# A change to a kernel

A Trainium2 kernel in raw Bass. Each change is traced through the code before it is run; then its result is given, and at the end why.

## The inputs

From the reference program:

~~~python
D_MODEL = 1024
BATCH = 1
SEQ = 1024
DEPTH = 1
N_MEM = 256
HEAD_DIM = 64
MIX_WIDTH = D_MODEL
NSA_HEADS = (MIX_WIDTH // 2) // HEAD_DIM
NSA_KV_GROUPS = 2
NSA_HPG = NSA_HEADS // NSA_KV_GROUPS
NSA_WIDTH = NSA_HEADS * HEAD_DIM
NSA_KV_WIDTH = NSA_KV_GROUPS * HEAD_DIM
CMP_BLOCK = 32
CMP_STRIDE = 16
CMP_HIDDEN = 2 * HEAD_DIM
SEL_BLOCK = 64
SEL_TOPK = 8
WINDOW = 512
Q_BLOCK = 128
RET_HEADS = (MIX_WIDTH - NSA_WIDTH) // HEAD_DIM
RET_WIDTH = RET_HEADS * HEAD_DIM
RET_CHUNK = 128
ROPE_BASE = 10000.0
PROJ_WIDTH = NSA_WIDTH + 6 * NSA_KV_WIDTH + 3 * NSA_HEADS + 4 * RET_WIDTH
PROJ_SPLIT_POINTS = (NSA_WIDTH, NSA_WIDTH + 6 * NSA_KV_WIDTH,
                     NSA_WIDTH + 6 * NSA_KV_WIDTH + 3 * NSA_HEADS)
MEM_HEADS = 4
MEM_WIDTH = MEM_HEADS * HEAD_DIM
N_GROUPS = 4
EXPERTS_PER_GROUP = 8
N_EXPERTS = N_GROUPS * EXPERTS_PER_GROUP
TOP_K_IN_GROUP = 2
EXPERT_FF = D_MODEL // 4
MOE_BLOCK = 128
EPS = 1e-6
NEG_INF = -1e30
FORCE_SCORE = 1e9
~~~

The reference program's inputs, by name, type and shape:

~~~text
x: float32 [1, 1024, 1024]
mem: float32 [1, 256, 1024]
mix_norm: float32 [1, 1024]
w_in: float32 [1, 1024, 3352]
nsa_q_norm: float32 [1, 64]
nsa_kcmp_norm: float32 [1, 64]
nsa_ksel_norm: float32 [1, 64]
nsa_kwin_norm: float32 [1, 64]
cmp_pos_k: float32 [1, 32, 64]
cmp_pos_v: float32 [1, 32, 64]
cmp_k_w1: float32 [1, 2048, 128]
cmp_k_w2: float32 [1, 128, 64]
cmp_v_w1: float32 [1, 2048, 128]
cmp_v_w2: float32 [1, 128, 64]
nsa_out_norm: float32 [1, 512]
ret_out_norm: float32 [1, 512]
w_out: float32 [1, 1024, 1024]
mem_x_norm: float32 [1, 1024]
mem_kv_norm: float32 [1, 1024]
mem_wq: float32 [1, 1024, 256]
mem_wkv: float32 [1, 1024, 512]
mem_q_norm: float32 [1, 64]
mem_k_norm: float32 [1, 64]
mem_wo: float32 [1, 256, 1024]
ffn_norm: float32 [1, 1024]
router_group_w: float32 [1, 1024, 4]
router_group_b: float32 [1, 4]
router_expert_w: float32 [1, 4, 1024, 8]
router_expert_b: float32 [1, 4, 8]
exp_w_gate: float32 [1, 32, 1024, 256]
exp_w_up: float32 [1, 32, 1024, 256]
exp_w_down: float32 [1, 32, 256, 1024]
~~~

## The kernel

This version passes the check below. Parts that the changes do not touch are left out, as marked.

~~~python
from contextlib import ExitStack
import numpy as np
import concourse.bass as bass
from concourse import mybir
F32 = mybir.dt.float32
F32R = mybir.dt.float32r
BF16 = mybir.dt.bfloat16
I32 = mybir.dt.int32
ALU = mybir.AluOpType
ACT = mybir.ActivationFunctionType
AX = mybir.AxisListType
P = 128
D = 1024
S = 1024
KT = D // P
NT = S // P
# ... lines 17 to 29 left out
EG = 8
# ... lines 31 to 36 left out
STEPS = 3
ROUNDS = NE // SLOTS - 1
BASE = 4 + STEPS * ROUNDS
# ... lines 40 to 48 left out
    at, places = 0, {}
# ... lines 50 to 54 left out
MIDDLE, NMIDDLE = pack([("causal", 128), ("window", 128), ("cbias", 512), ("cmask", 64), ("impa", 128), ("impb", 128),
                        ("selm", 16), ("esel", 1024)])
LATE, NLATE = pack([("before", 128), ("ones", 128), ("iota", 128), ("thr", 16), ("tie", 32), ("free", 32), ("first", 32), ("left", 32), ("nth", 32), ("sevens", 3), ("settle", 2 * TURNS_MAX), ("pref8", 8),
# ... lines 58 to 77 left out
def keep_warm(nc, m, bank, n, moving=None):
    for _ in range(n):
        nc.tensor.matmul(bank, m.c("ident"), (moving or m.early)[:, 0:512], start=True, stop=True)
# ... lines 81 to 94 left out
def phase_project(nc, m, io):
    with ExitStack() as st:
        sem = phase_semaphores(nc, m)
        sb = lambda n, s, d=F32: st.enter_context(nc.sbuf_tensor(n, s, d))
        ps = lambda n: st.enter_context(nc.psum_tensor(n, [P, 512], F32))
        part = lambda at, n: m.arena[:, at:at + n]
        ring = [part(k * PIECE, PIECE) for k in range(HELD)]
        at = HELD * PIECE
# ... lines 103 to 180 left out
        with nc.Block() as block:
            @block.sync
            def _(sp):
# ... lines 184 to 235 left out
                def bring_next_stage():
# ... lines 237 to 239 left out
                    first = MIDDLE["causal"][0]
                    sp.dma_start(m.causal0, io["middle"][:, first:first + P]).then_inc(m.causal0_in, 16)
# ... lines 242 to 421 left out
            def _(pool):
# ... lines 423 to 467 left out
                def last_sum(p, c):
                    to, first, second = [place(p, c, n) for n in ("t4", "b21", "t2")]
                    pool.wait_ge(piece_in[first % HELD], 16 * arrivals[first])
# ... lines 471 to 474 left out
                    tt(piece(to), piece(first), piece(second), ALU.subtract).then_inc(s["sum4"], 1)
                def copy_values(p, c, to, first):
                    pool.wait_ge(s["tail"], 5 * (NCHUNKS * p + c + 1))
                    pool.wait_ge(s["head"], 3 * (NCHUNKS * p + c + 1))
                    nc.gpsimd.tensor_copy(to[:, 2 * p * P:2 * (p + 1) * P].rearrange("p (t n) -> p t n", t=2),
                                          raw[:, c, :, first:first + 128]).then_inc(s["copied"], 1)
# ... lines 481 to 508 left out
            def _(dve):
                tt, ts, red, stt = (nc.vector.tensor_tensor, nc.vector.tensor_scalar, nc.vector.tensor_reduce,
# ... lines 511 to 516 left out
                def sum_of(p, c, k):
                    name, x_, y_ = (("t3", "b22", "t1"), ("t1", "t1", "b11"), ("t2", "b22", "t1"))[k]
                    to, first, second = [place(p, c, n) for n in (name, x_, y_)]
                    for n in {0: (first, second), 1: (second,)}.get(k, ()):
# ... lines 521 to 526 left out
                    tt(piece(to), piece(first), piece(second), ALU.subtract).then_inc(s["sums"], 1)
# ... lines 528 to 538 left out
                def with_first(p, c):
# ... lines 540 to 543 left out
                    stt(to, region["b"][:, 0:h], xr[p % 2][:, 0:1], to, ALU.mult, ALU.add).then_inc(s["tail"], 1)
                def lower_right(p, c):
# ... lines 546 to 549 left out
                    stt(left, region["b"][:, 0:h], xr[p % 2][:, 1:2], left, ALU.mult, ALU.add).then_inc(s["tail"], 1)
                    dve.wait_ge(s["tail"], 5 * q + 2)
                    stt(right, region["d"][:, 0:h], xr[p % 2][:, 1:2], left, ALU.mult, ALU.add).then_inc(s["tail"], 1)
                def lower_left(p, c):
# ... lines 554 to 557 left out
                    stt(left, region["f"][:, 0:h], xr[p % 2][:, 1:2], left, ALU.mult, ALU.add).then_inc(s["tail"], 1)
                def upper_right(p, c):
# ... lines 560 to 562 left out
                    stt(to, region["d"][:, 0:h], xr[p % 2][:, 0:1], to, ALU.mult, ALU.add).then_inc(s["tail"], 1)
# ... lines 564 to 631 left out
                def mean_k(p, c, first, at_):
                    n = slice(at_, at_ + 4)
                    v = raw[:, c, :, first:first + 128]
# ... lines 635 to 640 left out
                def norm_k(p, b, c, first, at_):
# ... lines 642 to 644 left out
                    for dup in range(2):
                        tt(kd[:, b, :, :, dup, :], raw[:, c, :, first:first + 128].rearrange("p t (g d) -> p t g d", g=NG),
# ... lines 647 to 725 left out
            def _(pe):
                def plain():
                    blocks = ((A11, A12, "a"), (S3, A22, "d"), (A11, A12, "b"), (S3, A22, None))
                    for n, (first, second, to) in enumerate(blocks):
                        right = n // 2
                        out = (region[to] if to else inn[0])[:, 0:halves[0]]
                        for half, left in enumerate((first, second)):
# ... lines 733 to 931 left out
def phase_attend(nc, m, io):
    T = 2
    units = list(attention_units())
    before = list(m.taken)
    m.taken.clear()
    with ExitStack() as st:
# ... lines 938 to 1028 left out
        def chosen_at(slot, lag):
            k = choice_at(slot, lag)
            return chosen.index(CHOICE[k]) if k is not None and CHOICE[k] in chosen else None
        with nc.Block() as block:
            @block.sync
            def _(sp):
# ... lines 1035 to 1073 left out
                sp.dma_start(m.first[:, 0, :], ocv[0]).then_inc(m.first_in, 16)
                sp.dma_start(m.first[:, 1, :], io["x"][0:P, :]).then_inc(m.first_in, 16)
# ... lines 1076 to 1080 left out
            def _(pe):
                def scores(u):
# ... lines 1083 to 1098 left out
                    for first, last_, at in score_parts(n):
                        put = lambda a, b: dst[:, at + a - first:at + b - first]
                        marks = []
                        if not branch and i >= m.first_sel:
                            marks.append((first, last_, m.notselT[:, i - m.first_sel, g, :], m.eselb[:, first:last_]))
                        if branch and i >= 4 and first == 0:
# ... lines 1105 to 1107 left out
                        keys = kT[:, g, k0 * P + first:k0 * P + last_]
                        nc.tensor.matmul(put(first, last_), qhi[p % 2][:, h, :], keys, start=True, stop=False)
                        last = nc.tensor.matmul(put(first, last_), qlo[p % 2][:, h, :], keys,
# ... lines 1111 to 1225 left out
                    for a in range(4):
                        last = nc.tensor.matmul(K1[:, a * P:(a + 1) * P], cpT[k % 2][:, a, :],
                                                m.vc[:, a // 2].rearrange("p a d -> p (a d)"), start=True, stop=True)
                    last.then_inc(c["outed"], 1)
                def importance(k):
                    if k + 1 < NT:
                        pe.wait_ge(c["below"], k + 2)
                    for a in range(4):
                        last = nc.tensor.matmul(K0[:, a // 2 * NSEL:(a // 2 + 1) * NSEL], cpT[k % 2][:, a, :],
                                                m.c("selm"), start=a % 2 == 0, stop=a % 2 == 1)
                    last.then_inc(c["imped"], 1)
                def turn_unchosen(n):
                    pe.wait_ge(c["notsel"], n + 1)
                    for g in range(NG):
                        last = nc.tensor.transpose(K0[0:NSEL, g * P:(g + 1) * P], notsel[:, g, :], m.c("ident"))
                    last.then_inc(c["nturned"], 1)
# ... lines 1242 to 1247 stand in the diff
                    if 0 <= j < PACKS and b % 2 == 0:
                        for k in range(b, min(b + 2, blocks_of[j])):
                            values(j, k)
                    j = pack_at(u, BACK)
                    if j is not None:
                        back(j)
                    if 2 <= u < 6:
                        turn_memory(u - 2)
                    if u == 3:
                        second_layer()
                    if u == 6:
                        turn_compressed()
                    if 7 <= u < 11:
# ... lines 1261 to 1267 stand in the diff
                        compressed_scores(k)
                    k = choice_at(u, 9)
                    if k is not None:
                        compressed_values(k)
                    if chosen_at(u, 9) is not None:
                        importance(choice_at(u, 9))
# ... lines 1274 to 1282 stand in the diff
                for j, (k, n) in enumerate(pieces[u]):
                    f = first_piece[u] + j
                    if f % 2 == parity:
                        eng.wait_ge(s["turned"], f + 1)
                        if at == 1:
                            eng.wait_ge(m.ret_out, 16 * PAIRS)
                        if at >= 2:
                            eng.wait_ge(s["valued"], first_block[at - 1])
                        copy(place(at, k, n)[:, :, h, :],
                             tp[f % 2][:, 0:n * P].rearrange("p (k q) -> p k q", k=n)).then_inc(sem_, 1)
            @block.scalar
            def _(act):
                def softmax(u):
                    p, i, h, branch, _, n = units[u]
                    act.wait_ge(s["nmax"], u + 1)
                    if u >= 2:
                        act.wait_ge(s["turned"], first_piece[u - 1])
# ... lines 1300 to 1348 left out
                for u in range(SLOTS_USED):
                    n = chosen_at(u, 13)
                    if n is not None:
                        act.wait_ge(c["nturned"], n + 1)
                        act.wait_ge(c["cleared"], 1)
                        nc.scalar.activation(m.notselT[0:NSEL, chosen[n] - m.first_sel],
                                             K0[0:NSEL, 0:NG * P].rearrange("p (g q) -> p g q", g=NG),
                                             ACT.Copy).then_inc(c["nevac"], 1)
                    if 2 <= u < U + 2:
                        evacuate(act, lambda o, a: nc.scalar.activation(o, a, ACT.Copy), u - 2, 0, s["evac0"])
                    if u < U:
                        softmax(u)
                    j = pack_at(u, TAKE)
                    if j is not None:
                        take(j)
                    if u == 0:
                        gate(1)
                    if u in (4, 5):
                        squares_of_memory(u - 4)
                    if u == 7:
# ... lines 1369 to 1375 stand in the diff
                        act.wait_ge(c["below"], k + 1)
                        nc.scalar.activation(csc[k % 2], csc[k % 2], ACT.Exp).then_inc(c["expd"], 1)
                    k = choice_at(u, 7)
                    if k is not None:
                        act.wait_ge(c["pturned"], k + 1)
                        if k >= 2:
                            act.wait_ge(c["outed"], k - 1)
                            done = len([1 for q in CHOICE[:k - 1] if q >= m.first_sel])
                            if done:
                                act.wait_ge(c["imped"], done)
                        nc.scalar.activation(cpT[k % 2], K1.rearrange("p (k q) -> p k q", k=4),
                                             ACT.Copy).then_inc(c["pevac"], 1)
                    k = choice_at(u, 10)
                    if k is not None:
                        act.wait_ge(c["outed"], k + 1)
                        nc.scalar.activation(gcmp[CHOICE[k]], K1, ACT.Copy).then_inc(c["kept"], 1)
            @block.gpsimd
# ... lines 1393 to 1448 left out
            def _(dve):
# ... lines 1450 to 1586 left out
                for u in range(SLOTS_USED):
# ... lines 1588 to 1619 left out
                    n = chosen_at(u, 10)
# ... lines 1621 to 1651 left out
def phase_mix(nc, m, io, out):
# ... lines 1653 to 1661 left out
    before = list(m.taken)
    m.taken.clear()
    with ExitStack() as st:
# ... lines 1665 to 1667 left out
        row = lambda t: others[:, t - 1, :] if t else m.row0
        x1 = lambda t: row(t)[:, 0:D]
        root = lambda t: row(t)[:, D:D + 1]
        ps = lambda n, w=512: st.enter_context(nc.psum_tensor(n, [P, w], F32))
        o = [m.first[:, 0, :], sb("xo1", [P, D])[:]]
# ... lines 1673 to 1714 left out
        with nc.Block() as block:
            @block.sync
            def _(sp):
# ... lines 1718 to 1728 left out
                sp.dma_start(m.late[:], io["late"]).then_inc(s["late_in"], 16)
# ... lines 1730 to 1732 left out
                for step in range(1, len(steps)):
# ... lines 1734 to 1746 left out
                    if 0 <= t < NT:
# ... lines 1748 to 1750 left out
                        sp.dma_start(rv[t], row(t)).then_inc(s["kept"], 16)
# ... lines 1752 to 1758 left out
            def _(pe):
# ... lines 1760 to 1852 left out
                keep_warm(nc, m, sc[:, 0:512], 3)
# ... lines 1854 to 1920 left out
            def _(pool):
# ... lines 1922 to 1927 left out
                for k, (to, first, second) in enumerate((("t3", "b22", "b12"), ("t1", "b12", "b11"), ("t2", "b22", "t1"),
# ... lines 1929 to 1931 left out
                    tt(weight[to], weight[first], weight[second], ALU.subtract).then_inc(s["wsum"], 1)
# ... lines 1933 to 2113 left out
def spread(t):
    n = MAXI - BASE
    return t[:, BASE:BASE + STEPS * n].rearrange("p (o j) -> p o j", j=STEPS)[:, :, 1]
def phase_experts(nc, m, io, out):
    with ExitStack() as st:
        sem = phase_semaphores(nc, m)
        sb = lambda n, s, d=F32: st.enter_context(nc.sbuf_tensor(n, s, d))
        ps = lambda n, w=512: st.enter_context(nc.psum_tensor(n, [P, w], F32))
        idx, to, put = [[sb(f"e{n}{j}", [P, 1], I32) for j in range(k)] for n, k in (("idx", ROWS_RING), ("to", STEPS), ("put", STEPS))]
        mark, omark, ymark, bmark, zero, idle = [
            sb(n, [P, 1], I32) for n in "emark eomark eymark ebmark ezero eidle".split()]
        xg, y = m.xg, m.y
        gs, d = m.gexp, m.dexp
        free = m.early[:, P:]
        hot = m.spare[:, NE * NE:NE * NE + 2 * NT * NE].rearrange("p (k t e) -> p k t e", k=2, t=NT)
        prod = m.spare[:, NE * NE + 2 * NT * NE:].rearrange("p (k t e) -> p k t e", k=2, t=NT)
        diag, less, named = [m.spare[0:NE, k * NE:(k + 1) * NE] for k in range(3)]
        both, rplace = [m.spare[:, 128 + k * 256:128 + (k + 1) * 256].rearrange("p (t e) -> p t e", t=NT) for k in range(2)]
        cmp_ = m.spare[:, 640:640 + 7 * NE].rearrange("p (e j) -> p e j", e=NE)
        cnt, key, rank, item_of, cap, here, more, over, ovst, ones, lane = [
# ... lines 2134 to 2140 stand in the diff
        tok, small = [free[:, k:k + MAXI] for k in (2 * P, 2 * P + MAXI)]
        PART = NT // 2
        flat = lambda t: t.rearrange("p k t -> p (k t)")
        xT = m.kmT[:].rearrange("p a b n -> p (a b n)").rearrange("p (k q) -> p k q", k=KT)
        sg, h = m.vm[:, 0, :], m.vm[:, 1, :]
        hT = free[:, 0:2 * P].rearrange("p (k q) -> p k q", k=2)
        whot = sb("ewh", [P, 2 * NT, 4, MAXI], BF16)
        ihot = whot[:].rearrange("p n j i -> p (n j i)")[:, 0:2 * NT * 2 * MAXI].rearrange("p (n a i) -> p n a i", a=2, i=MAXI)
        lhot = ihot.rearrange("p n a i -> p (n a i)")[:, 0:NT * 8].rearrange("p (t a i) -> p t a i", a=2, i=4)
        gw, rec = [sb("e" + n, [P, NT]) for n in ("gw", "rec")]
        wts, left = [free[:, at:at + 2 * NT].rearrange("p (k t) -> p k t", k=2) for at in (450, 450 + 2 * NT)]
        part = [sb(f"epart{j}", [P, 2, NT], BF16) for j in range(4)]
        maps = free[:, 2 * P:2 * P + 4 * MAXI].rearrange("p (a i) -> p a i", a=4)
        wrow = sb("ewrow", [P, 4 + STEPS * TURNS_MAX])
        versus = m.hits[:].rearrange("p n i -> p (n i)")[:, 0:(MAXI - BASE) * NE].rearrange("p (a b) -> p a b", b=NE)
        ends, owner = sb("eends", [P, 3]), sb("eowner", [P, 14])
        own3 = free[:, 530:572].rearrange("p (a b) -> p a b", b=3)
        same = free[:, 572:572 + 3 * (ROUNDS - 1)].rearrange("p (a b) -> p a b", a=3)
        clash = free[:, 600:600 + 2 * (ROUNDS - 1)].rearrange("p (a b) -> p a b", a=2)
        settled = sb("esettled", [P, 2, TURNS_MAX], I32)
        tp = [ps("etp0"), ps("etp1")]
        gu, th = ps("egu"), ps("eth")
# ... lines 2163 to 2166 left out
        s = {n: sem("e_" + n) for n in (
            "idx put copied again turned xT0 xT1 gated silu h hturned hT down0 down y0 y mark omark ymark bmark chain whot weighed cleared to "
            "listed blanked").split()}
        got = [sem(f"e_got{k}") for k in range(ROWS_RING)]
        kept, back = [[sem(f"e_{n}{j}") for j in range(STEPS)] for n in ("kept", "back")]
# ... lines 2172 to 2174 left out
        FIXED = 4 + STEPS * AHEAD
        FIRST = 4 + SLOTS * AHEAD
        def nth(b, j):
            return j if b is None else STEPS * b + FIXED + j
# ... lines 2179 to 2185 left out
        def brought(b, j):
            return turn(b, j, STEPS) - (2 if buf(b, j) == 2 else 1)
        def buf(b, j):
            return place(b, j + 2, STEPS)
        def used(b, j):
            return turn(b, j, STEPS)
        def after(b, j):
            if b is None:
                return (None, j + 1) if j < FIXED - 1 else (0, 0)
            return (b, j + 1) if j < STEPS - 1 else (b + 1, 0)
        def weights(b, j):
            if b is None and j < 4:
                return [j]
            r, q = (0, j) if b is not None else divmod(j - 4, STEPS)
# ... lines 2200 to 2210 left out
        def over_items(eng, body):
            for j in range(FIXED):
                body(None, j)
            eng.wait_ge(s["listed"], 1)
            last = last_of(eng)
            with eng.Fori(0, last + 1) as b:
                for j in range(STEPS):
                    body(b, j)
            return last
        with nc.Block() as block:
            @block.sync
            def _(sp):
# ... lines 2223 to 2249 left out
                with sp.Fori(0, last) as b:
                    load("gated", nth(b, 0) + 1, looped(b + 1, 0), load_gateup)
                    load("down", nth(b, 0), looped(b, 2), load_down)
                    load("gated", nth(b, 1) + 1, looped(b + 1, 1), load_gateup)
                    load("down", nth(b, 0) + 1, looped(b + 1, 0), load_down)
                    load("gated", nth(b, 2) + 1, looped(b + 1, 2), load_gateup)
                    load("down", nth(b, 1) + 1, looped(b + 1, 1), load_down)
                load("down", nth(last, 0), looped(last, 2), load_down)
            @block.gpsimd
            def _(pool):
                def row_of(b, j):
                    return m.rows[:, bass.ds(nth(b, j), 1)]
                def gather(b, j, freed=None):
                    n, k = nth(b, j), place(b, j, ROWS_RING)
# ... lines 2264 to 2276 left out
                def bring(b, j, other=None):
                    n, k = nth(b, j), buf(b, j)
                    if b is not None or j >= STEPS:
                        pool.wait_ge(kept[k], 16 * (used(b, j) - 1) if b is None else 16 * (b + used(0, j) - 1))
                    if other is not None:
                        pool.wait_ge(kept[(k + 1) % STEPS], other)
# ... lines 2283 to 2290 left out
                    nc.gpsimd.tensor_copy(to[k][:], m.again[:, bass.ds(nth(b, j), 1)]).then_inc(s["to"], 1)
# ... lines 2292 to 2297 left out
                def add(b, j):
                    n, k = nth(b, j), buf(b, j)
# ... lines 2300 to 2321 left out
                for n in range(FIXED):
                    ahead = n + ROWS_RING
                    if ahead < FIXED + STEPS:
                        gather(*((None, ahead) if ahead < FIXED else (0, ahead - FIXED)), freed=n)
                    r, q = divmod(n - 3, STEPS)
# ... lines 2327 to 2332 left out
                with pool.Fori(0, last) as b:
                    other = settled_at(1, bass.ds(b + AHEAD, 1))
                    gather(b + 1, 0, freed=nth(b, 0))
                    bring(b, 1, other)
                    add(b, 0)
                    gather(b + 1, 1, freed=nth(b, 1))
# ... lines 2339 to 2341 left out
                    gather(b + 1, 2, freed=nth(b, 2))
# ... lines 2343 to 2345 left out
                gather(last + 1, 0, freed=nth(last, 0))
# ... lines 2347 to 2351 left out
                for j in range(STEPS):
# ... lines 2353 to 2355 left out
                for k in range(ROWS_RING):
                    if k not in [place(0, j, ROWS_RING) for j in range(STEPS)]:
                        pool.wait_ge(got[k], 16 * len(range(k, FIXED, ROWS_RING)))
            @block.tensor
            def _(pe):
# ... lines 2361 to 2369 left out
                def gates(b, j):
                    n = nth(b, j)
                    pe.wait_ge(s["xT0"], 4 * n + 4)
                    pe.wait_ge(s["xT1"], n + 1)
                    for c in range(KT):
# ... lines 2375 to 2379 left out
                        for slot, _, r in lanes(b, j):
                            last = nc.tensor.matmul(gu[r, :], xT[:, c, r], gateup[slot][:, c, :], start=c == 0,
# ... lines 2382 to 2396 left out
                def turn_h(b, j):
                    pe.wait_ge(s["h"], nth(b, j) + 1)
# ... lines 2399 to 2415 left out
                def body(b, j):
                    gates(b, j)
                    if b is None and j == 1:
                        map_rows()
                    turn_x(*after(b, j))
                    if b is None and j:
                        down(None, j - 1, j - 1)
                    elif b is not None and j:
                        down(b, j - 1, nth(b, j - 1))
                    elif b is not None:
                        down(b - 1, 2, nth(b, 0) - 1)
                    turn_h(b, j)
                pe.wait_ge(rs["both"], 1)
                rows = both[:].rearrange("p t e -> p (t e)")
                nc.tensor.matmul(tot[:, 0:256], m.c("ones"), rows, start=True, stop=True).then_inc(rs["counted"], 1)
                nc.tensor.matmul(pp[:, 0:256], m.c("before"), rows, start=True, stop=False)
                for t in range(NT - 1):
                    last = nc.tensor.matmul(pp[:, NE * (t + 1):256], m.c("ones"),
                                            bc(both[:, t, :].unsqueeze(1), [P, NT - 1 - t, NE]),
                                            start=False, stop=t == NT - 2)
                last.then_inc(rs["placed"], 1)
                pe.wait_ge(rs["keyed"], 1)
                nc.tensor.matmul(tot[:, 256:256 + NE], m.c("ones")[0:NE, :], less, start=True,
                                 stop=True).then_inc(rs["ranked"], 1)
                pe.wait_ge(rs["lead"], 3)
                for n in range(NT):
                    last = nc.tensor.matmul(rm[:, 0:8], rhot[:, n, :], lhot[:, n].rearrange("p a i -> p (a i)"),
                                            start=n == 0, stop=n == NT - 1)
                last.then_inc(rs["led"], 1)
                keep_warm(nc, m, gu[:], 3, m.late)
# ... lines 2446 to 2452 stand in the diff
                down(last, 2, nth(last, 2))
            @block.scalar
            def _(act):
                def take_x(b, j):
                    act.wait_ge(s["turned"], 2 * nth(b, j) + 1)
                    for c in range(4):
                        nc.scalar.activation(xT[:, c, :], tp[0][:, c * P:(c + 1) * P], ACT.Copy,
                                             scale=m.gainT[:, c:c + 1]).then_inc(s["xT0"], 1)
                def keep_row(b, j):
                    k = buf(b, j)
                    act.wait_ge(got[place(b, j, ROWS_RING)], 16 * turn(b, j, ROWS_RING))
                    if b is not None:
                        act.wait_ge(kept[k], 16 * (b + used(0, j) - 1))
                    elif j >= STEPS:
                        act.wait_ge(kept[k], 16 * (used(b, j) - 1))
                    nc.scalar.activation(y[k], held(b, j)[:, 0:D], ACT.Copy).then_inc(s["copied"], 1)
                def body(b, j):
                    n = nth(b, j)
                    act.wait_ge(s["gated"], n + 1)
                    nc.scalar.activation(sg[:], gu[:, 0:FF], ACT.Silu, scale=held(b, j)[:, D:D + 1]).then_inc(s["silu"], 1)
                    take_x(*after(b, j))
                    act.wait_ge(s["hturned"], n + 1)
                    nc.scalar.activation(hT, th[:, 0:2 * P].rearrange("p (k q) -> p k q", k=2), ACT.Copy).then_inc(s["hT"], 1)
                    keep_row(*after(b, j))
                act.wait_ge(rs["blank"], 1)
                for rows_ in xg:
                    nc.scalar.activation(rows_, bc(blank[:], [P, ROW]), ACT.Copy).then_inc(s["blanked"], 1)
                act.wait_ge(rs["gs"], 1)
                nc.scalar.activation(gs[:], gs[:], ACT.Exp).then_inc(rs["shares"], 1)
                act.wait_ge(rs["d"], 1)
                nc.scalar.activation(d[:], d[:], ACT.Exp).then_inc(rs["shares"], 1)
                take_x(None, 0)
                keep_row(None, 0)
                over_items(act, body)
            @block.vector
            def _(dve):
                def take_x(b, j):
                    dve.wait_ge(s["turned"], 2 * nth(b, j) + 2)
# ... lines 2491 to 2511 stand in the diff
                            lists()
                    elif j:
                        add_y(buf(b, j - 1), b + brought(0, j - 1), nth(b, j - 1))
                    else:
                        add_y(buf(0, 2), b + brought(0, 2) - 1, nth(b, 0) - 1)
                def add_y(k, uses, n):
                    if uses is None:
                        dve.wait_ge(s["copied"], n + 1)
                    else:
                        dve.wait_ge(back[k], 16 * uses)
                    for half in range(2):
                        c = slice(512 * half, 512 * half + 512)
                        dve.wait_ge(s[("down0", "down")[half]], n + 1)
                        nc.vector.scalar_tensor_tensor(y[k][:, c], yp[half][:], wrow[:, bass.ds(n, 1)], y[k][:, c], ALU.mult,
                                                       ALU.add).then_inc(s[("y0", "y")[half]], 1)
                def token_weights():
                    dve.wait_ge(rs["shares"], 2)
                    done(nc.vector.tensor_reduce(gw[:], m.gexp[:], AX.X, ALU.add))
                    done(nc.vector.reciprocal(gw[:], gw[:]))
                    done(nc.vector.tensor_scalar(rec[:], m.dexp[:], 1.0, None, ALU.add))
                    done(nc.vector.reciprocal(rec[:], rec[:]))
                    done(nc.vector.tensor_tensor(wts[:, 0, :], gw[:], rec[:], ALU.mult))
                    done(nc.vector.tensor_tensor(wts[:, 1, :], wts[:, 0, :], m.dexp[:], ALU.mult))
                    done(nc.vector.tensor_copy(part[0][:], wts))
                    done(nc.vector.tensor_tensor(left, wts, part[0][:], ALU.subtract))
                    done(nc.vector.tensor_copy(part[1][:], left))
                    done(nc.vector.tensor_tensor(left, left, part[1][:], ALU.subtract))
# ... lines 2539 to 2544 stand in the diff
                                                ALU.mult).then_inc(s["whot"], 1)
                def row_weights():
                    dve.wait_ge(s["weighed"], 1)
                    done(nc.vector.tensor_copy(maps, wm[:, 0:4 * MAXI].rearrange("p (a i) -> p a i", a=4)))
                    done(nc.vector.tensor_tensor(maps[:, 0, :], maps[:, 0, :], maps[:, 1, :], ALU.add))
                    done(nc.vector.tensor_tensor(maps[:, 0, :], maps[:, 0, :], maps[:, 2, :], ALU.add))
                    done(nc.vector.tensor_copy(wrow[:, 0:BASE], maps[:, 0, 0:BASE]))
                    done(nc.vector.tensor_copy(spread(wrow), maps[:, 0, BASE:MAXI]))
                    for again, at_, where in ((m.again[:, 4:BASE], m.rows[:, 4:BASE], slice(4, BASE)),
                                              (spread(m.again), spread(m.rows), slice(BASE, MAXI))):
                        nc.vector.scalar_tensor_tensor(again, maps[:, 3, where], float(4 * S), at_, ALU.mult,
                                                       ALU.add).then_inc(s["again"], 1)
                def lists():
                    stt = nc.vector.scalar_tensor_tensor
                    dve.wait_ge(s["whot"], 4)
                    n = MAXI - BASE
# ... lines 2561 to 2563 left out
                    done(ts(m.listed[:, 0:n], m.listed[:, 0:n], float(NE - 1), None, ALU.min))
# ... lines 2565 to 2567 left out
                    done(stt(ends[:], ends[:], -1.0, m.c("sevens"), ALU.mult, ALU.add))
# ... lines 2569 to 2591 left out
                stt = nc.vector.scalar_tensor_tensor
                v, fill, second, side, ovend = m.pair, m.nth, m.second, m.side, m.ovend
                dve.wait_ge(rs["counted"], 1)
                done(red(cnt, tot[:, 0:256].rearrange("p (t e) -> p e t", t=NT), AX.X, ALU.add))
                done(stt(key, cnt, float(NE), m.c("tie"), ALU.mult, ALU.add))
# ... lines 2597 to 2600 left out
                done(stt(key, rank, -1e5, key, ALU.mult, ALU.add))
                def own(row):
                    done(tt(diag, row[0:NE, :], m.c("ident")[0:NE, 0:NE], ALU.mult))
# ... lines 2604 to 2609 left out
                first = lambda t: t.rearrange("p t (g e) -> p t g e", g=4)[:, :, :, 0]
                done(stt(lead, first(pp[:, 0:256].rearrange("p (t e) -> p t e", t=NT)), 1.0, first(both), ALU.add,
                         ALU.mult))
                done(red(at[:, 0, :], lead, AX.X, ALU.add))
                done(ts(row[:, 0, :], at[:, 0, :], -1.0, None, ALU.add))
                tt(rhot[:, 0:NT], bc(m.c("iota").unsqueeze(1), [P, NT, P]),
                   bc(row[:, 0, :].unsqueeze(2), [P, NT, P]), ALU.is_equal).then_inc(rs["lead"], 1)
                tt(lhot[:, :, 0, :], first(both), bc(m.c("place").unsqueeze(2), [P, NT, 4]),
                   ALU.mult).then_inc(rs["lead"], 1)
                tt(lhot[:, :, 1, :], first(both), bc(m.c("tile")[:, 0:NT].unsqueeze(2), [P, NT, 4]),
                   ALU.mult).then_inc(rs["lead"], 1)
                def token_of(n, out_):
                    done(nc.vector.tensor_copy(small[:, 0:n], rm[:, 0:n]))
                    done(stt(tok[:, 0:n], rm[:, n:2 * n], float(P), small[:, 0:n], ALU.mult, ALU.add))
                    done(ts(small[:, 0:n], tok[:, 0:n], 0.0, float(NONE + 1), ALU.is_equal, ALU.mult))
                    if out_ is None:
                        done(stt(tok[:, 0:n], tok[:, 0:n], -1.0, small[:, 0:n], ALU.add, ALU.add))
                    else:
                        stt(out_, tok[:, 0:n], -1.0, small[:, 0:n], ALU.add, ALU.add).then_inc(rs["early"], 1)
                dve.wait_ge(rs["led"], 1)
                token_of(4, m.rows[:, 0:4])
                dve.wait_ge(rs["ranked"], 1)
                done(ts(v[:], tot[:, 256:256 + NE], 17.5, None, ALU.is_gt))
                pairs = m.pairs
                done(nc.vector.tensor_tensor_scan(pairs[:], ones, v[:], 0.0, ALU.mult, ALU.add))
                done(tt(fill[:], v[:], m.c("left"), ALU.mult))
                done(tt(fill[:], fill[:], pairs[:], ALU.subtract))
                done(tt(fill[:], fill[:], m.c("nth"), ALU.add))
# ... lines 2638 to 2643 stand in the diff
                done(tt(lane, lane, m.c("first"), ALU.add))
                own(lane)
                ts(named, m.c("item")[0:NE, 0:NE], col[0:NE, :], m.c("place")[0:NE, :], ALU.is_equal,
                   ALU.mult).then_inc(rs["laned"], 1)
                done(ts(cap, v[:], -64.0, float(P), ALU.mult, ALU.add))
                done(tt(here, v[:], side[:], ALU.subtract))
                dve.wait_ge(rs["picked"], 1)
# ... lines 2651 to 2661 stand in the diff
                thr = m.c("thr")[:, 1:8]
                done(tt(cmp_, bc(more.unsqueeze(2), [P, NE, 7]), bc(thr.unsqueeze(1), [P, NE, 7]), ALU.is_gt))
                done(red(over, cmp_, AX.X, ALU.add))
                done(nc.vector.tensor_tensor_scan(ovend[:], ones, over, 0.0, ALU.mult, ALU.add))
                done(tt(ovst, ovend[:], over, ALU.subtract))
                done(stt(more, ovst, 2.0, v[:], ALU.mult, ALU.add))
                done(ts(more, more, 64.0, float(P * (BASE - 1)), ALU.mult, ALU.add))
                done(tt(more, more, here, ALU.subtract))
                for k in range(2):
                    done(by_hot(hot[:, k], m.ehot[:, k]))
# ... lines 2672 to 2677 stand in the diff
                done(tt(rplace, rplace, pos, ALU.add))
                done(tt(prod[:], hot[:], bc(rplace.unsqueeze(1), [P, 2, NT, NE]), ALU.mult))
                done(red(flat(at), prod[:].rearrange("p k t e -> p (k t) e"), AX.X, ALU.add))
                done(ts(item[:], at, -63.5, 1.0 / P, ALU.add, ALU.mult))
# ... lines 2682 to 2687 stand in the diff
                for k, value in enumerate(("place", "tile")):
                    tt(ihot[:, :, k], hits[:], bc(m.c(value).unsqueeze(2), [P, 2 * NT, MAXI]),
                       ALU.mult).then_inc(rs["ihot"], 1)
                for b in range(2 * NT // PART):
                    c = slice(b * PART, (b + 1) * PART)
                    tt(rhot[:, c], bc(m.c("iota").unsqueeze(1), [P, PART, P]),
                       bc(flat(row)[:, c].unsqueeze(2), [P, PART, P]), ALU.is_equal).then_inc(rs["rhot"], 1)
                done(ts(m.rounds[:], ovend[:, NE - 1:NE], float(ROUNDS - 1 - AHEAD), None, ALU.add))
                def item_rows():
                    dve.wait_ge(rs["mapped"], 1)
                    token_of(MAXI, None)
                    done(nc.vector.tensor_copy(m.rows[:, 4:BASE], tok[:, 4:BASE]))
                    nc.vector.tensor_copy(spread(m.rows), tok[:, BASE:MAXI]).then_inc(rs["rowed"], 1)
                    dve.wait_ge(rs["rowed"], 1)
                last = over_items(dve, body)
                add_y(buf(0, 2), last + brought(0, 2), nth(last, 2))
def build(nc, io, out):
    with ExitStack() as st:
# ... lines 2706 to 2714 left out
        m.early = sb("early", [P, NEARLY])
        comp = sb("first", [P, 2 * (CS // 2) * (NG * NC + 2)])
        m.first = comp[:, 0:2 * S].rearrange("p (r d) -> p r d", r=2)
# ... lines 2718 to 2732 left out
        def const(name):
            places, tile = next((p, t) for p, t in ((EARLY, m.early), (MIDDLE, m.middle), (LATE, m.late)) if name in p)
# ... lines 2735 to 2737 left out
        m.middle = m.late = None
# ... lines 2739 to 2749 left out
        with ExitStack() as st2:
# ... lines 2751 to 2755 left out
            m.bank = [st2.enter_context(nc.psum_tensor(f"asc{b}", [P, S], F32)) for b in range(2)]
# ... lines 2757 to 2767 left out
        m.late = sb("late", [P, NLATE])
# ... lines 2769 to 2773 left out
        m.y = [m.first[:, 0, :], m.first[:, 1, :], sb("ey2", [P, D])[:]]
# ... lines 2775 to 2778 left out
        m.pair, m.pairs, m.nth, m.second, m.side, m.ovend = [
            sb("r" + n, [P, NE]) for n in "pair pairs nth second side ovend".split()]
# ... lines 2781 to 2783 left out
        m.rows, m.again = [sb(n, [P, 4 + STEPS * (TURNS_MAX + 1)], I32) for n in ("rows", "again")]
# ... lines 2785 to 2788 left out
    at = lambda n: slice(EARLY[n][0], EARLY[n][0] + EARLY[n][1])
# ... lines 2790 to 2799 left out
    at = lambda n: slice(MIDDLE[n][0], MIDDLE[n][0] + MIDDLE[n][1])
# ... lines 2801 to 2820 left out
def late_tables():
    t = np.zeros((P, NLATE), np.float32)
    at = lambda n: slice(LATE[n][0], LATE[n][0] + LATE[n][1])
# ... lines 2824 to 2830 left out
    nth = e - e // EG - 1
    t[:, at("tie")] = np.where(fixed, 1e6 - e, NE - 1 - e)[None, :]
    t[:, at("free")] = ~fixed[None, :]
    t[:, at("first")] = np.where(fixed, e // EG, 4)[None, :]
    t[:, at("nth")] = nth[None, :]
# ... lines 2836 to 2838 left out
    t[:, at("left")] = 14 - nth[None, :]
# ... lines 2840 to 2854 left out
def kernel(**inputs):
# ... lines 2856 to 2866 left out
    arrays = {
# ... lines 2868 to 2887 left out
        "early": early_tables(), "middle": middle_tables(), "late": late_tables(), "rope": rope_tables(),
# ... lines 2889 to 2897 left out
~~~

## The check

Each version is built for the chip and then run in the instruction-level simulator with its race detector on. The run must end, and the outputs must be finite and agree with the reference within bounds. A version can fail by a data race, a semaphore race, a deadlock, NaN or inf, wrong values, a read of memory that it has not written, or a refusal by the build. The simulator fills memory that was never written with NaN and refuses most reads of bytes that still belong to an earlier tile.

## Change 1, to the kernel above

~~~diff
--- before.py
+++ after.py
@@ -1242,6 +1242,9 @@
                 for u in range(SLOTS_USED):
                     if u < U:
                         scores(u)
+                    n = chosen_at(u, 12)
+                    if n is not None:
+                        turn_unchosen(n)
                     if 2 <= u < U + 2:
                         turn(u - 2)
                     j, b = divmod(u - VALUES, NH)
@@ -1261,7 +1264,7 @@
                         project_memory(0, u - 7)
                     if 9 <= u < 13:
                         project_memory(1, u - 9)
-                    if u == 25:
+                    if u == 26:
                         turn_memory_keys()
                     k = choice_at(u, 0)
                     if k is not None:
@@ -1274,9 +1277,6 @@
                     k = choice_at(u, 6)
                     if k is not None:
                         turn_compressed_probs(k)
-                    n = chosen_at(u, 12)
-                    if n is not None:
-                        turn_unchosen(n)
                 keep_warm(nc, m, sc[0][:, 0:512], 2)
             def evacuate(eng, copy, u, parity, sem_):
                 h, at = units[u][2], u // NH
@@ -1369,7 +1369,7 @@
                         compressed_keys()
                     if u in (11, 13):
                         memory_rows((11, 13).index(u))
-                    if u == 26:
+                    if u == 27:
                         memory_keys()
                     k = choice_at(u, 2)
                     if k is not None:
@@ -2134,7 +2134,7 @@
             m.spare[:, NE * NE + 2 * NT * NE + k * NE:NE * NE + 2 * NT * NE + (k + 1) * NE] for k in range(11)]
         low, col, blank = sb("rlow", [P, 4]), sb("rcol", [P, 1]), sb("rblank", [P, 1])
         eboth = free[:, 400:400 + NT * EG].rearrange("p (t e) -> p t e", e=EG)
-        at, row = [free[:, k:k + 2 * NT].rearrange("p (k t) -> p k t", k=2) for k in (32, 48)]
+        at, row = [free[:, k:k + 2 * NT].rearrange("p (k t) -> p k t", k=2) for k in (32, 500)]
         item = m.item
         lead = free[:, 0:4 * NT].rearrange("p (t g) -> p t g", g=4)
         rhot, hits = m.rhot, m.hits
@@ -2446,7 +2446,7 @@
                 pe.wait_ge(rs["laned"], 1)
                 nc.tensor.matmul(tot[:, 256 + NE:256 + 2 * NE], m.c("ones")[0:NE, :], named, start=True,
                                  stop=True).then_inc(rs["picked"], 1)
-                keep_warm(nc, m, gu[:], 1, m.late)
+                keep_warm(nc, m, gu[:], 3, m.late)
                 turn_x(None, 0)
                 keep_warm(nc, m, gu[:], 2, m.late)
                 last = over_items(pe, body)
@@ -2491,21 +2491,24 @@
                     tt(xT[:, 4:8, :], tp[1][:].rearrange("p (k q) -> p k q", k=4),
                        bc(m.gainT[:, 4:8].unsqueeze(2), [P, 4, P]), ALU.mult).then_inc(s["xT1"], 1)
                 tt, ts, red = nc.vector.tensor_tensor, nc.vector.tensor_scalar, nc.vector.tensor_reduce
-                def body(b, j):
-                    n = nth(b, j)
-                    if b is None and j == 2:
-                        row_weights()
-                        add_y(buf(None, 0), None, 0)
-                    dve.wait_ge(s["silu"], n + 1)
+                def make_h(b, j):
+                    dve.wait_ge(s["silu"], nth(b, j) + 1)
                     dve.wait_ge(got[place(b, j, ROWS_RING)], 16 * turn(b, j, ROWS_RING))
                     nc.vector.scalar_tensor_tensor(h[:], gu[:, FF:2 * FF], held(b, j)[:, D:D + 1], sg[:], ALU.mult,
                                                    ALU.mult).then_inc(s["h"], 1)
                     take_x(*after(b, j))
+                def body(b, j):
+                    if b is None and j == 2:
+                        row_weights()
+                        add_y(buf(None, 0), None, 0)
+                    if b is not None or j:
+                        make_h(b, j)
                     if b is None and j == 0:
                         done(nc.vector.memset(wrow[:], 0.0))
+                        token_weights()
                     elif b is None and j == 1:
                         item_rows()
-                        token_weights()
+                        weight_hots()
                     elif b is None:
                         add_y(buf(None, j - 1), brought(None, j - 1) if j > 4 else None, j - 1)
                         if j == 2:
@@ -2539,6 +2542,7 @@
                     done(nc.vector.tensor_copy(part[2][:], left))
                     for k in range(2):
                         done(tt(part[3][:, k], m.item[:, k], m.item[:, 1 - k], ALU.is_lt))
+                def weight_hots():
                     for j in range(4):
                         nc.vector.tensor_tensor(whot[:, :, j], m.hits[:],
                                                 bc(part[j][:].rearrange("p k t -> p (k t)").unsqueeze(2), [P, 2 * NT, MAXI]),
@@ -2638,6 +2642,10 @@
                 done(ts(second[:], fill[:], 6.5, None, ALU.is_gt))
                 done(ts(side[:], second[:], -2.0, 1.0, ALU.mult, ALU.add))
                 done(tt(side[:], side[:], v[:], ALU.mult))
+                done(stt(item_of, fill[:], float(STEPS), side[:], ALU.mult, ALU.add))
+                done(stt(item_of, second[:], -19.0, item_of, ALU.mult, ALU.add))
+                done(tt(item_of, item_of, m.c("free"), ALU.mult))
+                done(tt(item_of, item_of, m.c("first"), ALU.add))
                 done(stt(lane, fill[:], float(SLOTS), m.side[:], ALU.mult, ALU.add))
                 done(stt(lane, m.second[:], -25.0, lane, ALU.mult, ALU.add))
                 done(tt(lane, lane, m.c("free"), ALU.mult))
@@ -2651,11 +2659,6 @@
                 ts(m.experts[:, 0:NE], tot[:, 256 + NE:256 + 2 * NE], -1.0, None, ALU.add).then_inc(rs["named"], 1)
                 tt(gs[:], m.lg[:, :, 0:4], bc(m.gmax[:].unsqueeze(2), [P, NT, 4]), ALU.subtract).then_inc(rs["gs"], 1)
                 tt(d[:], m.top[:, 1], m.top[:, 0], ALU.subtract).then_inc(rs["d"], 1)
-                take_x(None, 0)
-                done(stt(item_of, fill[:], float(STEPS), side[:], ALU.mult, ALU.add))
-                done(stt(item_of, second[:], -19.0, item_of, ALU.mult, ALU.add))
-                done(tt(item_of, item_of, m.c("free"), ALU.mult))
-                done(tt(item_of, item_of, m.c("first"), ALU.add))
                 done(stt(here, item_of, 4.0, here, ALU.mult, ALU.add))
                 done(ts(here, here, 32.0, None, ALU.mult))
                 done(stt(more, v[:], 64.0, cnt, ALU.mult, ALU.add))
@@ -2672,6 +2675,7 @@
                 dve.wait_ge(rs["placed"], 1)
                 every = lambda t: bc(t.unsqueeze(1), [P, NT, NE])
                 pos = pp[:, 0:256].rearrange("p (t e) -> p t e", t=NT)
+                take_x(None, 0)
                 done(tt(rplace, pos, every(cap), ALU.is_ge))
                 done(tt(rplace, rplace, every(more), ALU.mult))
                 done(tt(rplace, rplace, every(here), ALU.add))
@@ -2682,6 +2686,7 @@
                 done(ts(item[:], item[:], float(3 << 22), None, ALU.add))
                 done(ts(item[:], item[:], -float(3 << 22), None, ALU.add))
                 done(stt(row, item[:], -float(P), at, ALU.mult, ALU.add))
+                make_h(None, 0)
                 tt(hits[:], bc(m.c("item").unsqueeze(1), [P, 2 * NT, MAXI]),
                    bc(flat(item[:]).unsqueeze(2), [P, 2 * NT, MAXI]), ALU.is_equal).then_inc(rs["hit"], 1)
                 dve.wait_ge(rs["hit"], 1)
~~~

### Trace

1. The hunks, in order:
 - PE attend loop: `turn_unchosen(n)` (transposes into `K0`, waits `c["notsel"]`, raises `c["nturned"]`) moves from the end of slot u to just after `scores(u)`.
 - `turn_memory_keys()` on PE moves from slot 25 to 26, and `memory_keys()` on ACT from 26 to 27.
 - `row` moves from `free[:,48:64]` to `free[:,500:516]`.
 - PE `keep_warm` into `gu` goes from 1 to 3 matmuls.
 - DVE `body` is split: `make_h` is new, and item (None,0) is left out of `body`. `token_weights` moves to (None,0), and its last loop becomes `weight_hots`, run after `item_rows`.
 - Four `item_of` operations move before `lane`.
 - `take_x(None, 0)` moves after the wait on `placed`; `make_h(None, 0)` goes in after `row` is computed.

2. Can the earlier `turn_unchosen` deadlock? It waits `pe.wait_ge(c["notsel"], n + 1)` at lag 12, and the DVE's `chosen_at(u, 10)` handles the same n two slots earlier. PE slot u now waits before `turn(u - 2)`. ACT evacuates u-2 in its own slot u, so that turn feeds slot-u work, not DVE slot u-2. ACT reads `c["nturned"]` at lag 13, one slot later still. No cycle appears in the printed lines; the DVE body of that slot is left out.

3. Does `K0` suffer from the new order? Users seen are `importance` (lag 9), the transposes (lag 12) and ACT's `notselT` copy (lag 13). `importance(k)` waits `c["below"]` for k+2, so scores of k+1 precede it. For one choice, the order 9, 12, 13 is unchanged by the move. Within a slot, the transposes would clash only with work of another choice at its lag 0, 6 or 9, and the slots of `CHOICE` are left out. The interior of `turn_memory_keys` and its bank are left out too; its two halves shift by the same one slot, preserving their distance. Nothing printed breaks, but this stays partly unseen.

4. Why must `row` move? `hT = free[:, 0:2 * P]` covers columns 0 to 255. After `make_h(None, 0)` raises `s["h"]`, PE runs `turn_h`, and ACT writes `hT` while the DVE still builds `rhot` from `row`. At 48 that would race. At 500 to 515: `wts` is 450 to 465, `left` 466 to 481, `own3` begins at 530 and `eboth` ends at 463. For `tok`, `small` and `maps` MAXI is needed; its line is left out. With SLOTS=4 (its line is left out) BASE is 25, and with MAXI 48 `maps` ends at 256+192=448. `clash` already lies at 600 and above, so the width covers 516.

5. What else lives under `hT` after the new `make_h`? `at` (32 to 47) is last read by `done(stt(row, item[:], -float(P), at, ...))`, the line just before it. `lead` (0 to 31) is reduced much earlier. The later operations before `over_items` use `item`, `row`, `hits`, `rhot`, `ihot`, `ovend`, `m.rounds` and constants. No read in that range is left.

6. Can `make_h(None, 0)` hang? It waits `silu>=1`, `got[0]>=16`, and then `take_x(None,1)` waits `turned>=4`.
 - `silu`: ACT needs `gated>=1`, from PE `gates(None,0)`, which needs `xT0>=4` (ACT) and `xT1>=1`. The DVE's `take_x(None,0)` stands earlier in its queue.
 - ACT first passes `gs` and `d`, raised before by the DVE, and `keep_row(None,0)`, which rests on the first gathers. Those use rows 0 to 3, written by `token_of(4, ...)`.
 - `turned>=4`: PE `turn_x(None,1)` stands before `turn_h` in `body(None,0)`. `map_rows`, which needs the DVE's later hits, runs only at j=1.
 So no DVE result beyond the current point is required.

7. Does PE running ahead overwrite PSUM that the DVE still needs? Newly early after `h>=1` are `turn_h` into `th`, then `gates(None,1)` into `gu`. The DVE's reads of `tot` are long over; `pos` in `pp` is consumed by `done(tt(rplace, rplace, pos, ALU.add))` before `make_h`. Thus even an alias of `pp` with `th` in the omitted allocation lines would be safe at that point. `gu` is read by `silu` and `make_h`, and PE reaches `gates(None,1)` only after `turn_h` waits on `h`. `map_rows` still waits on the hits, and `item_rows` reads `rm` only after `mapped`.

8. Is `xT` overwritten under `gates(None,0)`? `take_x(None,1)` waits on transposes issued after those matmuls; the Trainium skill's TensorE page says matmuls start and complete in program order, so `turned` at 4 means the reads are finished.

9. Do moved `item_of` bytes survive? `item_of` is slice k=3 of `m.spare` from 1536: columns 1632 to 1663. Between the new writes and `done(stt(here, item_of, 4.0, ...))` the printed code writes `lane` (k=10), `diag` and `named` (below column 96), `cap` (k=4) and `here` (k=5). `prod` overlaps but is written after use. `fill`, `second` and `side` have the same values in both positions, and `done` orders each dependent operation.

10. Is `token_weights` legal earlier? `rs["shares"]>=2` comes from ACT before its items. It writes `gw`, `rec`, `wts`, `left`, `part`; none overlaps `tok`, `small` or `row`. `part[3]` reads `m.item`, already rounded. `whot` shares bytes with `ihot`, which `map_rows` reads; could the hot writes start too soon? `weight_hots()` follows `item_rows()`, whose `dve.wait_ge(rs["mapped"], 1)` closes that.

11. Is each item's h made exactly once, in order? (None,0) is done before `over_items`, and `if b is not None or j` skips only that one. At (None,1), `make_h` waits `silu>=2`. At (None,2), `row_weights` and `add_y` still come first, and in the loop b is a register value, so every j passes. `s["h"]` counts therefore match `nth`. `lists()` still finds `whot` at 4.

12. The extra `keep_warm` matmuls write `gu` before `gates(None,0)` starts its own group with `start=c == 0`, on the same queue. Nothing reads the warm values, and `m.late` as moving operand is already used that way.

13. Weighing: no fault is found in the printed lines. The riskiest access is ACT's earlier write of `hT` beside DVE reads; the move of `row` to 500 and the placing of `make_h` after the last read of `at` close it. What remains is the `K0` traffic and memory-key slots, whose deciding lines are partly left out. The forecast is a pass.

Verdict before the run: it passes the check (chance of passing: 77 in 100).

### Result

The version passed the check.

## Why change 1 passed

A near version failed with a data race:

~~~text
RaceCondition: Single-core race (core 0)
READ(early) without proper synchronization with prior op WRITE(early) which is Activation instruction #636, but this READ is only synchronized with Activation instructions through #631.
Prior Instruction I-13030 : ACT Activation wait:S[e_hturned]>=1 out=[dt.float32@early_set+128:[[768, 128], [1, 256]]] in=[dt.float32@eth_set:[[512, 128], [1, 256]], 0, 1, 0] func=ActivationFunctionType.Copy  update:S[e_hT]++1
[cut]
~~~

From that version to this one:

~~~diff
--- before.py
+++ after.py
@@ -2135,5 +2135,5 @@
         low, col, blank = sb("rlow", [P, 4]), sb("rcol", [P, 1]), sb("rblank", [P, 1])
         eboth = free[:, 400:400 + NT * EG].rearrange("p (t e) -> p t e", e=EG)
-        at, row = [free[:, k:k + 2 * NT].rearrange("p (k t) -> p k t", k=2) for k in (32, 48)]
+        at, row = [free[:, k:k + 2 * NT].rearrange("p (k t) -> p k t", k=2) for k in (32, 500)]
         item = m.item
         lead = free[:, 0:4 * NT].rearrange("p (t g) -> p t g", g=4)
~~~

The easiest place to break is the new `make_h(None, 0)`. Its `.then_inc(s["h"], 1)` lets PE run `turn_h`, and ACT then writes `hT = free[:, 0:2 * P]`. DVE meanwhile still builds `rhot` from `flat(row)[:, c]`, in four pieces, with nothing ordering the two. Before the change, h was made only inside `over_items`, after `rhot` had been issued.

The line that keeps it right places `row` at 500, so it covers `free` columns 500 to 515, outside the 0 to 255 of `hT`. `at`, at 32 to 47, may stay there because its last reader, `done(stt(row, item[:], -float(P), at, ...))`, stands just before `make_h`.

The near version differs only in keeping `row` at 48, columns 48 to 63. Its message names the ACT write `early_set+128`, 256 columns wide, after `S[e_hturned]>=1`: exactly the first item's `hT`. The read of `early` that it reports is synchronized with Activation only through #631, not with #636. The printed part of the message does not name the reader. The position of `row` is the only difference, and the only printed read of `row` after `make_h(None, 0)` is the `rhot` comparison. The numbers agree: in ACT's `body` the four copies of `take_x` stand between the first item's `Silu` and its `hT` write, so #631 is that `Silu`, the last ACT instruction that `make_h(None, 0)` waits for.

The rule comes from the code and the message: accesses by two engines to the same bytes, at least one of them a write, need a semaphore order or separate bytes.

The trace in hindsight. The forecast was right. Steps 4 and 5 decided it: step 4 says of `row` "At 48 that would race", which the near run confirms, and step 5 shows that `at` is no longer read. The recounts hold: `row` 500 to 515, `wts` 450 to 465, `left` 466 to 481, `own3` from 530, `item_of` 1632 to 1663, and `turned` at 4 for `take_x(None, 1)`. Step 3 rested on left-out lines for the `K0` traffic and the memory-key slots, step 2 for the DVE body, and step 4 for SLOTS and MAXI. The pass settles these doubts for the simulator only; a chip was not run.

To carry over. When work that starts another engine is moved ahead of remaining reads, list every buffer that engine may now write early and compare its column range with each view of the same tensor still to be read.
